# A change to a kernel

A Trainium2 kernel in Tile for eight cores. Each change is traced through the code before it is run; then its result is given, and at the end why.

## The inputs

From the reference program:

~~~python
D_MODEL = 1024
BATCH = 1
SEQ = 1024
DEPTH = 1
GRID_W = 64
CTX_LEN = 256
D_RNN = D_MODEL
LRU_BLOCKS = 8
LRU_BLOCK_W = D_RNN // LRU_BLOCKS
LRU_CONV_W = 4
LRU_CONV_LEFT = 2
LRU_C = 8.0
NA_HEADS = 16
HEAD_DIM = 64
D_ATT = NA_HEADS * HEAD_DIM
NA_ROWS = 8
NA_COLS = 16
ROPE_BASE = 10000.0
D_FF = ((8 * D_MODEL // 3 + 127) // 128) * 128
FFN_CONV_W = 3
FFN_CONV_LEFT = 1
N_MOD = 6
EPS = 1e-6
NEG_INF = -1e30
IN_SPLITS = (D_RNN, D_RNN + D_ATT, D_RNN + 2 * D_ATT, 2 * D_RNN + 2 * D_ATT, 2 * D_RNN + 3 * D_ATT, 2 * D_RNN + 3 * D_ATT + D_MODEL)
IN_COLS = 2 * D_RNN + 3 * D_ATT + 2 * D_MODEL
CTX_KV_COLS = D_RNN + 2 * D_ATT
kernel_name = 'hybrid_rglru_natten_dit_block'
_drawn_inputs = setup_float32
def setup_float32(seed: int = 0) -> dict:
    key = jax.random.key(0)
    ks = jax.random.split(key, 32)
    L = DEPTH
    def nrm(k, shape, scale):
        return jax.random.normal(k, shape, jnp.float32) * scale
    a0 = jax.random.uniform(ks[15], (L, 2, D_RNN), jnp.float32, 0.9, 0.999)
    return {
        'x': nrm(ks[0], (BATCH, SEQ, D_MODEL), 1.0),
        'c': nrm(ks[1], (BATCH, D_MODEL), 1.0),
        'ctx': nrm(ks[2], (BATCH, CTX_LEN, D_MODEL), 1.0),
        'c_ctx': nrm(ks[3], (D_MODEL,), 1.0),
        'w_mod': nrm(ks[4], (L, D_MODEL, N_MOD * D_MODEL), 0.5 * D_MODEL ** -0.5),
        'b_mod': nrm(ks[5], (L, N_MOD * D_MODEL), 0.02),
        'norm_mix_g': 1.0 + nrm(ks[6], (L, D_MODEL), 0.02),
        'norm_ffn_g': 1.0 + nrm(ks[7], (L, D_MODEL), 0.02),
        'w_in': nrm(ks[8], (L, D_MODEL, IN_COLS), D_MODEL ** -0.5),
        'lru_conv_w': nrm(ks[9], (L, LRU_CONV_W, D_RNN), LRU_CONV_W ** -0.5),
        'lru_conv_b': nrm(ks[10], (L, D_RNN), 0.02),
        'lru_wa': nrm(ks[11], (L, 2, LRU_BLOCKS, LRU_BLOCK_W, LRU_BLOCK_W), LRU_BLOCK_W ** -0.5),
        'lru_ba': nrm(ks[12], (L, 2, D_RNN), 0.02),
        'lru_wx': nrm(ks[13], (L, 2, LRU_BLOCKS, LRU_BLOCK_W, LRU_BLOCK_W), LRU_BLOCK_W ** -0.5),
        'lru_bx': nrm(ks[14], (L, 2, D_RNN), 0.02),
        'lru_lambda': jnp.log(a0) - jnp.log1p(-a0),
        'q_norm_g': 1.0 + nrm(ks[16], (L, HEAD_DIM), 0.02),
        'k_norm_g': 1.0 + nrm(ks[17], (L, HEAD_DIM), 0.02),
        'na_rpb': nrm(ks[18], (L, NA_HEADS, 2 * NA_ROWS - 1, 2 * NA_COLS - 1), 0.1),
        'w_rnn_out': nrm(ks[19], (L, D_RNN, D_MODEL), D_RNN ** -0.5),
        'w_na_out': nrm(ks[20], (L, D_ATT, D_MODEL), D_ATT ** -0.5),
        'w_out': nrm(ks[21], (L, D_MODEL, D_MODEL), D_MODEL ** -0.5),
        'w_up': nrm(ks[22], (L, D_MODEL, 2 * D_FF), D_MODEL ** -0.5),
        'ffn_conv_w': nrm(ks[23], (L, FFN_CONV_W, 2 * D_FF), FFN_CONV_W ** -0.5),
        'ffn_conv_b': nrm(ks[24], (L, 2 * D_FF), 0.02),
        'w_down': nrm(ks[25], (L, D_FF, D_MODEL), D_FF ** -0.5),
    }
def setup_float32(seed=0):
    import zlib
    import numpy as np
    out = dict(_drawn_inputs(seed))
    spreads = {}
    factors = {'ctx': 4.167,
     'norm_mix_g': 8.0,
     'norm_ffn_g': 8.0,
     'lru_conv_b': 5.432,
     'lru_ba': 8.0,
     'lru_bx': 8.0,
     'q_norm_g': 8.0,
     'k_norm_g': 8.0,
     'na_rpb': 39.143,
     'ffn_conv_b': 8.0}
    for name, (base, spread) in spreads.items():
        noise = np.random.default_rng([zlib.crc32(name.encode()), seed]).standard_normal(out[name].shape)
        drawn = base * np.exp(spread * noise) if base else spread * noise
        out[name] = __import__('jax').numpy.asarray(drawn.astype(out[name].dtype))
    for name, factor in factors.items():
        out[name] = (out[name] * factor).astype(out[name].dtype)
    return out
def setup_inputs():
    return {k: jnp.asarray(v).astype(jnp.bfloat16) for k, v in setup_float32(0).items()}
~~~

## The kernel

This version passes the check below. Parts that the changes do not touch are left out, as marked.

~~~python
import numpy as np
import ml_dtypes
from concourse import mybir, bass
from concourse.libnrt import get_dma_mask_from_physical, logical_to_physical_core_id, PhysicalAddress
A = mybir.AluOpType
AF = mybir.ActivationFunctionType
AX = mybir.AxisListType
BF = mybir.dt.bfloat16
F32 = mybir.dt.float32
ALL = ("core_a", "core_b", "hbm")
EPS = 1e-6
NWARM = 20
BIG = 1e30
def input_shard_spec():
    return {
        "x": (None, ALL, None),
        "c": (None, ALL),
        "ctx": (None, ALL, None),
        "c_ctx": (ALL,),
        "w_mod": (None, ALL, None),
        "lru_conv_w": (None, None, ALL),
        "lru_conv_b": (None, ALL),
# ... lines 23 to 30 left out
class Mem:
    def __init__(self, pool):
        self.pool = pool
        self.placed = []
        self.plan = {}
    def decl(self, name, shape, dt, t0, t1):
        n = 1
        for s in shape[1:]:
            n *= s
        size = n * (4 if dt == F32 else 2)
        size = (size + 63) // 64 * 64
        self.plan[name] = [shape, dt, size, t0, t1, None]
    def _pack(self, order):
        placed, top = [], 0
        for name in order:
# ... lines 46 to 69 left out
    def get(self, name):
        shape, dt, size, t0, t1, off = self.plan[name]
        return self.pool.tile(shape, dt, offset=off, name=name)
def kernel(tc, ins, outs):
    nc = tc.nc
    out = outs[0]
    G = [list(range(8))]
    V, S, P_, T = nc.vector, nc.scalar, nc.gpsimd, nc.tensor
# ... lines 78 to 103 left out
    with tc.sbuf_pool(name="sb", bufs=1) as pool, \
# ... lines 105 to 107 left out
         tc.tile_pool(name="dr", bufs=1, space=bass.MemoryType.DRAM) as dpool:
        M = Mem(pool)
        D = M.decl
        END = 9
# ... lines 112 to 196 left out
        NEARLY = 3
# ... lines 198 to 224 left out
        def g(name):
            if name not in t:
                t[name] = M.get(name)
            return t[name]
        SYNC = mybir.DependencyInfo(mybir.DependencyClass.Sync, mybir.DependencyReason.DATA)
        NOSYNC = mybir.DependencyInfo(mybir.DependencyClass.NoSync, mybir.DependencyReason.DATA)
        def after(inst, *others, sync=True):
            for o in others:
                if o is not None:
                    tc.add_manual_dep(inst.ins, o.ins.name, SYNC if sync else NOSYNC, reason="order")
            return inst
        def ld(out_ap, in_ap, *deps, eng=None):
            return after((eng or nc.sync).dma_start(out=out_ap, in_=in_ap), *deps)
        nc.scalar.preload_act_table_set("natural_log_exp_and_others")
        xt, ct, c2, wm1 = g("xt"), g("ct"), g("c2"), g("wm1")
# ... lines 240 to 244 left out
        ld(wm1[:], ins["w_mod"][0][:, 0:2048])
        pid = nc.sync.partition_id()
        hb = pid & 1
        wv = ins["w_in"][0].rearrange("(k p) (s b c) -> p k s b c", p=128, s=7, b=8)
        def ldwin(s, *deps):
            return ld(g(f"win{s}")[:], wv[:, :, s, bass.ds(pid, 1), :].rearrange("p k b c -> p k (b c)"), *deps)
        ldwin(0)
        ld(ct[:], ins["ctx"][0])
        ident, rotm, blkm, onesm = (consts[:, i] for i in range(4))
        pr0, pr1 = g("pr0"), g("pr1")
        def prow(dst, rows, eng=None):
            r = 0
            for name, n in rows:
                if n:
                    src = ins[name][0]
                    src = src.rearrange("(r c) -> r c", c=128) if len(src.shape) == 1 else src
                    ld(dst[r:r + n, :], src, eng=eng)
                    r += n
                else:
                    src = ins[name][:]
                    ld(dst[r:r + 1, :].rearrange("o (a c) -> o a c", a=2), bass.AP(tensor=src.tensor, offset=src.offset, ap=[[64, 1], [0, 2], [1, 64]]), eng=eng)
                    r += 1
        scr = dpool.tile([1, 1088], BF, name="scr")
# ... lines 268 to 276 left out
        for o, n in ((0, 2), (258, 3), (1285, 1)):
            P_.memset(xrp[:, o:o + n], 0.0)
        send1, send2 = g("send1"), g("send2")
        P_.memset(send1[:, 0:1, :, 0:1], 0.0)
        P_.memset(send1[:, 7:8, :, 129:130], 0.0)
        P_.memset(send2[:, 0:1, 0:1], 0.0)
        P_.memset(send2[:, 7:8, 129:130], 0.0)
        P_.tensor_scalar(rp[:, 1], rp[:, 0, ::-1], -1.0, None, A.mult)
        ld(scr[0:1, 17:1071].rearrange("o (r c) -> (o r) c", c=31), rp[:, 1])
        prow(pr1, [("lru_conv_w", 4), ("lru_conv_b", 1), ("lru_ba", 2), ("lru_bx", 2), ("lru_lambda", 2), ("norm_ffn_g", 8)])
        sc, cf, st, sqj = g("sc"), g("cf"), g("st"), g("sqj")
        V.tensor_scalar(cf[:, 0:2], c2[:], -80.0, None, A.max)
        S.activation(cf[:, 2:4], cf[:, 0:2], AF.Exp, scale=-1.0)
        V.tensor_scalar(cf[:, 2:4], cf[:, 2:4], 1.0, None, A.add)
        V.reciprocal(cf[:, 4:6], cf[:, 2:4])
# ... lines 292 to 294 left out
        V.tensor_tensor(st[:, 2:3], st[:, 0:1], st[:, 1:2], A.add)
        S.activation(st[:, 3:4], st[:, 2:3], AF.Ln, scale=1 / 1024, bias=eps[:, 0:1])
        S.activation(st[:, 4:5], st[:, 3:4], AF.Exp, scale=-0.5)
        xs, cst = g("xs"), g("cst")
        V.tensor_scalar(xs[:], xt[:], st[:, 4:5], None, A.mult)
# ... lines 300 to 302 left out
        pm = pB.tile([128, 512], F32, name="pb")
        gates = []
        for half in range(2):
            pt1 = pC.tile([128, 512], BF, name="pc")
            for k in range(4):
                kk = 4 * half + k
                T.transpose(pt1[:, k * 128:(k + 1) * 128], xs[:, kk * 128:(kk + 1) * 128], ident)
            if half == 0:
                i_ = V.tensor_copy(xsd[half][:].rearrange("p k c -> p (k c)"), pt1[:])
            else:
                i_ = S.activation(xsd[half][:].rearrange("p k c -> p (k c)"), pt1[:], AF.Identity)
            gates.append(i_)
        for b in range(16):
            T.matmul(pm[:, 2 * b:2 * b + 2], wm1[:, b * 128:(b + 1) * 128], sc[:], start=True, stop=True)
        V.tensor_copy(mp1[:], pm[:, 0:32])
        S.activation(sqj[0:32], ct[:], AF.Square, accum_out=st[0:32, 5:6])
        S.activation(st[0:32, 6:7], st[0:32, 5:6], AF.Ln, scale=1 / 1024, bias=eps[0:32, 0:1])
        S.activation(st[0:32, 7:8], st[0:32, 6:7], AF.Exp, scale=-0.5)
        V.tensor_scalar(cst[:], ct[:], st[0:32, 7:8], None, A.mult)
        pt2 = pC.tile([128, 512], BF, name="pc")
        for k in range(8):
            T.transpose(pt2[:, k * 32:(k + 1) * 32], cst[:, k * 128:(k + 1) * 128], ident[0:32, 0:32])
        gates.append(V.tensor_copy(xsd[2][:], pt2[:, 0:256].rearrange("p (k c) -> p k c", k=8)))
        par = g("par")
        pc0 = pC.tile([128, 512], BF, name="pc")
        T.transpose(pc0[:, 0:58], pr0[:], ident[0:58, 0:58])
        V.tensor_copy(par[:, 0:58], pc0[:, 0:58])
        with tc.collective(replica_groups=G, shared_outs=[mg1[:], xld[0][:], xld[1][:], xld[2][:]], sems=4) as cc:
# ... lines 331 to 336 left out
            cc.wait_inc(cc.sems[3], incm, acquire=[mg1[:]])
            for i, buf in enumerate(xld):
                cc.wait_inc(cc.sems[i], incs[i], acquire=[buf[:]])
        pw = pB.tile([128, 512], F32, name="pb")
        for _ in range(NWARM):
            T.matmul(pw[:], ident, consts[:].rearrange("p a b -> p (a b)"), start=True, stop=True)
        ldwin(1, gates[2])
        ldwin(4, gates[2])
# ... lines 345 to 353 left out
        ldwin(2, gates[2])
        gw = g("gw")
        ld(gw[:, 0:2], ins["lru_wa"][0].rearrange("d b k j -> k (d b) j"), gates[2])
        ld(gw[:, 2:4], ins["lru_wx"][0].rearrange("d b k j -> k (d b) j"), gates[2])
        ldwin(3, gates[2])
        ldwin(5, gates[2])
# ... lines 360 to 378 left out
        for k in range(8):
            src = xld[k // 4][:, :, k % 4, :]
            dst = xm[k][:, 256:1280].rearrange("p (r c) -> p r c", r=8)
            if k % 4 == 3:
                S.activation(dst, src, AF.Identity, scale=scx[:, k, 0:1], bias=m1[:, k, 0:1])
            else:
                lastxm = V.tensor_scalar(dst, src, scx[:, k, 0:1], m1[:, k, 0:1], A.mult, A.add)
        for k in range(8):
            lastxm = V.tensor_scalar(xm[k][:, 0:256].rearrange("p (r c) -> p r c", r=8), xld[2][:, :, k, :], scx[:, k, 1:2], m1[:, k, 1:2], A.mult, A.add)
        lc = g("lc")
        P_.tensor_scalar(lc[:, 8:9], qg, -0.125, None, A.mult)
        lastpe = [None]
        def proj(s):
            ps = pA.tile([128, 1024], F32, name="pa")
            w = g(f"win{s}")
            for k in range(8):
                for h in range(2):
                    lastpe[0] = T.matmul(ps[:, h * 512:(h + 1) * 512], w[:, k], xm[k][:, 256 + h * 512:256 + (h + 1) * 512], start=k == 0, stop=k == 7)
            return ps
        def projc(s):
            ps = pB.tile([128, 512], F32, name="pb")
            w = g(f"win{s}")
            for k in range(8):
                T.matmul(ps[:, 0:256], w[:, k], xm[k][:, 0:256], start=k == 0, stop=k == 7)
            return ps
        xc = g("xc")
        qp, kp, qr, kr = g("qp"), g("kp"), g("qr"), g("kr")
        last_norm = [None]
        def headnorm(ps, psc, dst, gain):
            sq, rs = g("sq"), g("rs")
            chunks = [(256, 512), (768, 512)] + ([(0, 256)] if psc is not None else [])
            def src(o, n):
                return ps[:, o - 256:o - 256 + n] if o else psc[:, 0:256]
            for o, n in chunks:
                S.activation(sq[:, o:o + n], src(o, n), AF.Square)
            for o, n in chunks:
                pq = pC.tile([128, 512], F32, name="pc")
                T.matmul(pq[:, 0:n], blkm, sq[:, o:o + n], start=True, stop=True)
                S.activation(rs[:, o:o + n], pq[:, 0:n], AF.Ln, bias=eps[:, 0:1])
                last_norm[0] = S.activation(rs[:, o:o + n], rs[:, o:o + n], AF.Exp, scale=-0.5)
            for o, n in chunks:
                od = o if psc is not None else o - 256
                V.scalar_tensor_tensor(dst[:, od:od + n], src(o, n), gain, rs[:, o:o + n], A.mult, A.mult)
                if o:
                    rope(dst[:, od:od + n], kr if psc is not None else qr, o - 256)
        def rope(src, dst, o):
            uw = g("uw")
            sl = slice(o, o + 512)
            V.tensor_tensor(uw[:, 1, sl], src, cs[:, 1, sl], A.mult)
            V.tensor_tensor(uw[:, 0, sl], src, cs[:, 0, sl], A.mult)
            pq = pC.tile([128, 512], F32, name="pc")
            T.matmul(pq[:], rotm, uw[:, 1, sl], start=True, stop=True)
            V.tensor_tensor(dst[:, sl], pq[:], uw[:, 0, sl], A.add)
        ps = proj(0)
        pc1 = pC.tile([128, 512], BF, name="pc")
        after(T.transpose(pc1[:, 0:19], pr1[:], ident[0:19, 0:19]), lastpe[0], sync=False)
        after(V.tensor_copy(par[:, 58:77], pc1[:, 0:19]), lastxm, sync=False)
        z = lc[:, 10:12]
        z2 = lc[:, 12:14]
        V.tensor_scalar(z, lam, -1.0, None, A.mult)
        V.tensor_scalar(z2, lam, -1.0, 0.0, A.mult, A.max)
        V.tensor_tensor(z, z, lam, A.max)
        S.activation(z, z, AF.Exp, scale=-1.0)
        S.activation(z, z, AF.Ln, bias=eps[:, 1:2])
        P_.tensor_tensor(z, z, z2, A.add)
        P_.tensor_scalar(lc[:, 0:2], z, -4.0, None, A.mult)
        P_.tensor_scalar(lc[:, 14:16], z, -8.0, None, A.mult)
        P_.tensor_scalar(lc[:, 4:6], ba, 0.5, None, A.mult)
        P_.tensor_scalar(lc[:, 6:8], bx, 0.5, None, A.mult)
        cdiag = g("cdiag")
        for j in range(4):
            lastcd = P_.tensor_scalar(cdiag[:, j], ident, cw[:, j:j + 1], None, A.mult)
        S.activation(xrp[:, 261:1285], ps[:], AF.Identity)
        ps = projc(0)
# ... lines 453 to 456 left out
        psq = proj(4)
        headnorm(psq, None, qp, lc[:, 8:9])
        def conv(o, n, base):
            pq = pB.tile([128, 512], F32, name="pb")
            for j in range(4):
                T.matmul(pq[:, 0:n], cdiag[:, j], xrp[:, base + j:base + j + n], start=j == 0, stop=j == 3)
            S.activation(xc[:, o:o + n], pq[:, 0:n], AF.Identity, bias=cb)
        for o, n, base in ((0, 256, 0), (256, 512, 259), (768, 512, 771)):
            conv(o, n, base)
        for h in range(2):
            for a in range(2):
                sl = slice(a * 64, a * 64 + 64)
                sel = P_.affine_select(out=braw[sl, h, :, 16:64], in_=braw[sl, h, :, 16:64], pattern=[[0, 14], [-1, 48]],
                                 compare_op=A.is_ge, fill=BIG, base=55, channel_multiplier=-1)
                after(sel, lastcd, sync=False)
                P_.affine_select(out=braw[sl, h, :, 0:48], in_=braw[sl, h, :, 0:48], pattern=[[0, 14], [1, 48]],
                                 compare_op=A.is_ge, fill=BIG, base=-56, channel_multiplier=1)
        tabs = {}
        for r0, j in ((0, 7), (2, 5), (4, 3), (12, 3), (14, 1)):
            for h in range(2):
# ... lines 477 to 484 left out
                else:
# ... lines 486 to 488 left out
                    tabs[r0, h] = tb
        fps = {}
        vv = g("vv")
        wv2 = g("win2")
        def vproj(*tiles):
            ps = pB.tile([128, 512], F32, name="pb")
            for i, tt in enumerate(tiles):
                o = 256 + tt * 128 if tt < 8 else (tt - 8) * 128
                for k in range(8):
                    T.matmul(ps[:, i * 128:(i + 1) * 128], xm[k][:, o:o + 128], wv2[:, k], start=k == 0, stop=k == 7)
            fps["v", tiles[0]] = ps, len(tiles)
        def vout(t0):
            ps, nt = fps["v", t0]
            V.tensor_copy(vv[:, t0:t0 + nt], ps[:, 0:128 * nt].rearrange("p (a b) -> p a b", b=128))
        chain = [gates[2], gates[2]]
        def paced(out_ap, in_ap):
            i_ = ld(out_ap, in_ap, chain[0])
            chain[0] = chain[1]
            chain[1] = i_
            return i_
        wsq = {}
        for nm, key in (("wr", "w_rnn_out"), ("wn", "w_na_out"), ("wo", "w_out")):
            v_ = ins[key][0].rearrange("(k p) n -> p k n", p=128)
            for i in range(4):
                paced(g(f"{nm}{i}")[:], v_[:, 2 * i:2 * i + 2])
                wsq[nm, 2 * i] = (f"{nm}{i}", 0)
                wsq[nm, 2 * i + 1] = (f"{nm}{i}", 1)
        def wmat(nm, k):
            a, b = wsq[nm, k]
            return g(a)[:, b]
        wuv = ins["w_up"][0].rearrange("(k p) (a h f c) -> p k h a (f c)", p=128, a=2, h=2, f=11)
        def load_wu(j):
            n = 2 if j < 5 else 1
            for a in range(2):
                paced(g(f"wu{j}")[:, :, a, 0:128 * n], wuv[:, :, bass.ds(hb, 1), a, 256 * j:256 * j + 128 * n].rearrange("p k h c -> p k (h c)"))
        gx = g("gx")
        mmt = g("mm")
        keep = {}
        CH = ((0, 256), (256, 512), (768, 512))
        gps = {}
        def gate_pe(d, c, which):
            o, n = CH[c]
            pq = pB.tile([128, 512], F32, name="pb")
            T.matmul(pq[:, 0:n], gw[:, d + 2 * which], xc[:, o:o + n], start=True, stop=True)
            gps[d, c, which] = pq
        def gate_act(d, c, which):
            o, n = CH[c]
            dst, b = (g(f"ti{d}"), 6 + d) if which else (g(f"tr{d}"), 4 + d)
            i_ = S.activation(dst[:, o:o + n], gps[d, c, which][:, 0:n], AF.Tanh, scale=0.5, bias=lc[:, b:b + 1])
            if d == 0 and c == 0 and not which:
                after(i_, last_norm[0], sync=False)
        def a_act(d):
            S.activation(g(f"a{d}")[:], g(f"tr{d}")[:], AF.Exp, scale=lc[:, d:d + 1], bias=lc[:, d:d + 1])
        def a2_act(d):
            S.activation(mmt[:, d], g(f"tr{d}")[:], AF.Exp, scale=lc[:, 14 + d:15 + d], bias=lc[:, 14 + d:15 + d])
        def clamp(d):
            V.tensor_scalar(mmt[:, d], mmt[:, d], 1.0, None, A.min)
        def tix(d):
            ti = g(f"ti{d}")
            V.scalar_tensor_tensor(ti[:], ti[:], 1.0, xc[:], A.add, A.mult)
        def root(d):
            S.activation(mmt[:, d], mmt[:, d], AF.Sqrt, bias=eps[:, 2:3], scale=-0.25)
            P_.tensor_tensor(mmt[:, d], mmt[:, d], g(f"ti{d}")[:], A.mult)
        def scan(d):
            tr, ti, a_ = g(f"tr{d}"), g(f"ti{d}"), g(f"a{d}")
            b_ = mmt[:, d]
            if d == 0:
                V.tensor_tensor_scan(tr[:], a_[:], b_, 0.0, A.mult, A.add)
            else:
                V.tensor_tensor_scan(tr[:, 0:256][:, ::-1], a_[:, 0:256][:, ::-1], b_[:, 0:256][:, ::-1], 0.0, A.mult, A.add)
                V.tensor_tensor_scan(tr[:, 256:1280][:, ::-1], a_[:, 256:1280][:, ::-1], b_[:, 256:1280][:, ::-1], tr[:, 0:1], A.mult, A.add)
        def yrnn():
            h0, h1 = g("tr0"), g("tr1")
            P_.tensor_tensor(h0[:, 256:1280], h0[:, 256:1280], h1[:, 256:1280], A.add)
            P_.tensor_tensor(send1[:, :, 0, 1:129], h0[:, 256:1280].rearrange("p (a b) -> p a b", a=8), gx[:].rearrange("p (a b) -> p a b", a=8), A.mult)
            P_.tensor_copy(send1[:, 1:8, 0:1, 0:1], send1[:, 0:7, 0:1, 128:129])
            P_.tensor_copy(send1[:, 0:7, 0:1, 129:130], send1[:, 1:8, 0:1, 1:2])
        def fill_pe(s, h, k0, k1):
            w = g(f"win{s}")
            if k0 == 0:
                fps[s, h] = pC.tile([128, 512], F32, name="pc")
            for k in range(k0, k1):
                T.matmul(fps[s, h][:], w[:, k], xm[k][:, 256 + h * 512:256 + (h + 1) * 512], start=k == 0, stop=k == 7)
        def fill_out(s, h):
            ps = fps[s, h]
            if s == 3:
                V.tensor_copy(gx[:, h * 512:(h + 1) * 512], ps[:])
            else:
                i = 1 if s == 5 else 2
                S.activation(send1[:, 4 * h:4 * h + 4, i, 1:129], ps[:].rearrange("p (a b) -> p a b", a=4), AF.Tanh, scale=0.5)
        def gelu():
            S.activation(gx[:], gx[:], AF.Gelu_apprx_tanh)
        def gatehalo():
            P_.tensor_copy(send1[:, 1:8, 1:3, 0:1], send1[:, 0:7, 1:3, 128:129])
            P_.tensor_copy(send1[:, 0:7, 1:3, 129:130], send1[:, 1:8, 1:3, 1:2])
        xres, m2 = g("xres"), g("m2")
        def mod2a():
            pm = pC.tile([128, 512], F32, name="pc")
            for b in range(32):
                T.matmul(pm[:, b:b + 1], wm2[:, b * 128:(b + 1) * 128], sc[:, 0:1], start=True, stop=True)
            mp2 = g("mp2")
            V.tensor_copy(mp2[:, 0:32], pm[:, 0:32])
            ptr = pB.tile([128, 1024], BF, name="pb")
            for k in range(8):
                T.transpose(ptr[:, k * 128:(k + 1) * 128], xt[:, k * 128:(k + 1) * 128], ident)
            V.tensor_copy(xres[:, :, 1:129], ptr[:].rearrange("p (k c) -> p k c", k=8))
            P_.tensor_copy(mp2[:, 32:40], xres[:, :, 1])
            P_.tensor_copy(mp2[:, 40:48], xres[:, :, 128])
            mg2 = g("mg2")
            with tc.collective(replica_groups=G, shared_outs=[mg2[:]], sems=1) as cc:
                (r,) = cc.sems
                inc = cc.remote_dma_broadcast_einops(mg2[:], mp2[:], remote_sem=r, repeat="R p f -> S p R f")
                cc.wait_inc(r, inc, acquire=[mg2[:]])
        def mod2b():
            mg2, hsel = g("mg2"), g("hsel")
            V.tensor_reduce(m2[:], mg2[:, :, 0:32].rearrange("p r f -> p f r"), AX.X, A.add)
# ... lines 605 to 614 left out
        def mod2c():
            onesf, diag5, mx5 = g("onesf"), g("diag5"), g("mx5")
            P_.memset(onesf[:], 1.0)
            for hh in range(2):
                pq = pC.tile([128, 512], F32, name="pc")
                for k in range(4):
                    kk = hh * 4 + k
                    V.tensor_scalar(diag5[:, kk % 2], ident, m2[:, 24 + kk:25 + kk], None, A.mult)
                    T.matmul(pq[:, k * 128:(k + 1) * 128], onesf[:], diag5[:, kk % 2], start=True, stop=True)
                V.tensor_copy(mx5[:, hh * 512:(hh + 1) * 512], pq[:])
            fpar = g("fpar")
            pf = pC.tile([128, 512], BF, name="pc")
            T.transpose(pf[:, 0:88], fr0[:], ident[0:88, 0:88])
            V.tensor_copy(fpar[:], pf[:, 0:88].rearrange("p (a b) -> p a b", a=4))
        ast, oN = g("ast"), g("oN")
        cnt = [0]
        st_ = {}
        def geo(n):
            i = n // 2
            r0 = 2 * i
            start = min(max(r0 - 4, 0), 8)
            nl = 576 if 4 <= r0 <= 10 else 512
            return i, n % 2, r0, start, nl, nl + 256
        def Sx(n):
            i, h, r0, start, nl, tot = geo(n)
            ps = pA.tile([128, 1024], F32, name="pa")
            hs = slice(64 * h, 64 * h + 64)
            T.matmul(ps[:, 0:512], qr[hs, i * 128:(i + 1) * 128], kr[hs, start * 64:start * 64 + 512], start=True, stop=True)
            if nl > 512:
                T.matmul(ps[:, 512:576], qr[hs, i * 128:(i + 1) * 128], kr[hs, start * 64 + 512:start * 64 + 576], start=True, stop=True)
            T.matmul(ps[:, nl:tot], qp[hs, i * 128:(i + 1) * 128], kp[hs, 0:256], start=True, stop=True)
            st_[n, "s"] = ps
        def TTR(n):
            i, h, r0, start, nl, tot = geo(n)
            V.tensor_tensor_reduce(g(f"sS{n % 3}")[:, 0:tot], st_[n, "s"][:, 0:tot], tabs[r0, h][:, 0:tot], 1.0, BIG, A.add, A.min, ast[:, i, h:h + 1])
        def EXP(n):
            i, h, r0, start, nl, tot = geo(n)
            S.activation(g(f"pP{n % 3}")[:, 0:tot], g(f"sS{n % 3}")[:, 0:tot], AF.Exp, scale=-1.0, bias=ast[:, i, h:h + 1], accum_out=ast[:, i, 2 + h:3 + h])
        def TR(n):
            i, h, r0, start, nl, tot = geo(n)
            pP = g(f"pP{n % 3}")
            ptp = pB.tile([128, 1024], BF, name="pb")
            srcs = [c * 128 for c in range(4)] + [nl, nl + 128]
            for c in range(6):
                T.transpose(ptp[:, c * 128:(c + 1) * 128], pP[:, srcs[c]:srcs[c] + 128], ident)
            if nl > 512:
                T.transpose(ptp[0:64, 768:896], pP[:, 512:576], ident)
            st_[n, "t"] = ptp
        def CP(n):
            i, h, r0, start, nl, tot = geo(n)
            pT, ptp = g(f"pT{n % 3}"), st_[n, "t"]
            if n % 2 and n >= 11:
                S.activation(pT[:, 0:6], ptp[:, 0:768].rearrange("p (a b) -> p a b", b=128), AF.Identity)
            else:
                V.tensor_copy(pT[:, 0:6], ptp[:, 0:768].rearrange("p (a b) -> p a b", b=128))
            if nl > 512:
                V.tensor_copy(pT[0:64, 6], ptp[0:64, 768:896])
        def PV(n):
            i, h, r0, start, nl, tot = geo(n)
            pT = g(f"pT{n % 3}")
            if h == 0:
                st_[i, "o"] = pC.tile([128, 512], F32, name="pc")
            po = st_[i, "o"]
            for _ in range(WARM.get(n, 0)):
                T.matmul(po[:, 192:512], ident, consts[:].rearrange("p a b -> p (a b)")[:, 0:320], start=True, stop=True)
            oh = po[:, h * 64:(h + 1) * 64]
            vs = [start // 2 + c for c in range(4)] + [8, 9]
            for c in range(6):
                T.matmul(oh, pT[:, c], vv[:, vs[c], h * 64:(h + 1) * 64], start=c == 0, stop=(c == 5 and nl == 512))
            if nl > 512:
                T.matmul(oh, pT[0:64, 6], vv[0:64, start // 2 + 4, h * 64:(h + 1) * 64], start=False, stop=True)
        def FINa(i):
            po, col = st_[i, "o"], ast[:, i]
            V.reciprocal(col[:, 4:6], col[:, 2:4])
            V.tensor_tensor(oN[:, i % 2].rearrange("p (h d) -> p h d", h=2), po[:, 0:128].rearrange("p (h d) -> p h d", h=2),
                            col[:, 4:6].unsqueeze(2).broadcast_to([128, 2, 64]), A.mult)
        def FINb(i):
            pot = st_[i, "o"][:, 128:192].bitcast(BF)
            T.transpose(pot, oN[:, i % 2], ident)
            V.tensor_copy(send2[:, i, 1:129], pot)
            if i > 0:
                P_.tensor_copy(send2[:, i, 0:1], send2[:, i - 1, 128:129])
                P_.tensor_copy(send2[:, i - 1, 129:130], send2[:, i, 1:2])
        def a2a1():
            recv1 = g("recv1")
            with tc.collective(replica_groups=G, shared_outs=[recv1[:]], sems=1) as cc:
                (r,) = cc.sems
                inc = cc.remote_dma_broadcast_einops(recv1[:].rearrange("p r a c -> p r (a c)"), send1[:].rearrange("p r a c -> p r (a c)"),
                                                     remote_sem=r, rearrange="R p S f -> S p R f")
                cc.wait_inc(r, inc, acquire=[recv1[:]])
            for j in range(3):
                load_wu(j)
        WARM = {n: 2 for n in range(12, 16)}
        pe_mid = {c + 3 * d: [(gate_pe, d, c, 0)] for d in range(2) for c in range(3)}
        pe_fill = {c + 3 * d: [(gate_pe, d, c, 1)] for d in range(2) for c in range(3)}
        act_mid = {c + 3 * d: [(gate_act, d, c, 0)] for d in range(2) for c in range(3)}
        act_fill = {c + 3 * d + 1: [(gate_act, d, c, 1)] for d in range(2) for c in range(3)}
        def add(tab, n, *items):
            tab.setdefault(n, []).extend(items)
        add(pe_fill, -1, (vproj, 0, 1, 2, 3), (vproj, 8, 9))
        add(pe_fill, 0, (mod2a,))
        add(pe_fill, 2, (vproj, 4, 5, 6, 7))
        add(pe_fill, 1, (fill_pe, 3, 0, 0, 4))
        add(pe_fill, 3, (fill_pe, 3, 0, 4, 8))
        add(pe_fill, 4, (fill_pe, 3, 1, 0, 4))
        add(pe_fill, 5, (fill_pe, 3, 1, 4, 8))
        add(pe_fill, 6, (fill_pe, 5, 0, 0, 4))
        add(pe_fill, 7, (fill_pe, 5, 0, 4, 8))
        add(pe_fill, 8, (fill_pe, 5, 1, 0, 8))
        add(pe_fill, 9, (fill_pe, 6, 0, 0, 4))
        add(pe_fill, 10, (fill_pe, 6, 0, 4, 8))
        add(pe_fill, 11, (fill_pe, 6, 1, 0, 4))
        add(pe_fill, 12, (fill_pe, 6, 1, 4, 8))
        add(act_fill, 4, (a2_act, 0))
        add(act_fill, 6, (a2_act, 1), (a_act, 0))
        add(act_fill, 8, (fill_out, 5, 0))
        add(act_fill, 9, (fill_out, 5, 1))
        add(act_fill, 11, (fill_out, 6, 0))
        add(act_fill, 13, (fill_out, 6, 1), (gatehalo,), (a2a1,))
        dve_mid = {0: [(vout, 0), (vout, 8)], 3: [(vout, 4)]}
        act_late = {7: [(root, 0), (root, 1), (gelu,), (a_act, 1)]}
        dve_early = {4: [(fill_out, 3, 0)], 6: [(fill_out, 3, 1)], 7: [(clamp, 1)]}
        dve_fill = {3: [(tix, 0)], 4: [(clamp, 0)], 6: [(tix, 1)], 7: [(mod2b,)], 8: [(scan, 0)], 9: [(scan, 1), (yrnn,)]}
        def run(tab, n):
            for f, *args in tab.get(n, ()):
                f(*args)
        with tc.manual_schedule(engines={mybir.EngineType.PE, mybir.EngineType.Activation, mybir.EngineType.DVE}):
            Sx(0)
            Sx(1)
            TTR(0)
            EXP(0)
            run(pe_fill, -1)
            for n in range(17):
                run(act_fill, n)
                run(dve_early, n)
                if n + 1 < 16:
                    TTR(n + 1)
                    EXP(n + 1)
                run(act_late, n)
                if n < 16:
                    TR(n)
                run(pe_mid, n)
                run(act_mid, n)
                run(dve_mid, n)
                if n >= 3 and n % 2 == 1:
                    FINb((n - 3) // 2)
                if n + 2 < 16:
                    Sx(n + 2)
                if n < 16:
                    CP(n)
                if n >= 1:
                    PV(n - 1)
                if n >= 2 and n % 2 == 0:
                    FINa(n // 2 - 1)
                run(pe_fill, n)
                run(dve_fill, n)
            FINb(7)
        recv1 = g("recv1")
        for j in range(3, 6):
            load_wu(j)
        og = [g("og0"), g("og1")]
        t1 = g("t1")
        for mm in range(4):
            pr = pB.tile([128, 512], F32, name="pb")
            for q in range(2):
                m = 2 * mm + q
                for k in range(8):
                    T.matmul(pr[:, q * 130:(q + 1) * 130], wmat("wr", k)[:, m * 128:(m + 1) * 128], recv1[:, k, 0], start=k == 0, stop=k == 7)
            V.scalar_tensor_tensor(t1[:, 2 * mm:2 * mm + 2], recv1[:, 2 * mm:2 * mm + 2, 1], 1.0, pr[:, 0:260].rearrange("p (a b) -> p a b", a=2), A.add, A.mult)
        mod2c()
        recv2 = g("recv2")
        with tc.collective(replica_groups=G, shared_outs=[recv2[:]], sems=1) as cc:
            (r,) = cc.sems
            inc = cc.remote_dma_broadcast_einops(recv2[:], send2[:], remote_sem=r, rearrange="R p S f -> S p R f")
            cc.wait_inc(r, inc, acquire=[recv2[:]])
        for nh in range(2):
            P_.memset(og[nh][:], 0.0)
        wdv = ins["w_down"][0].rearrange("(f p) n -> p f n", p=128)
        for j in range(6):
            n = 2 if j < 5 else 1
            paced(g(f"wd{j}")[:, 0:n], wdv[:, 2 * j:2 * j + n, :])
        t2, mgd, x1 = g("t2"), g("mgd"), g("x1")
        for mm in range(4):
            pn = pC.tile([128, 512], F32, name="pc")
            for q in range(2):
                m = 2 * mm + q
                for k in range(8):
                    T.matmul(pn[:, q * 130:(q + 1) * 130], wmat("wn", k)[:, m * 128:(m + 1) * 128], recv2[:, k], start=k == 0, stop=k == 7)
            V.scalar_tensor_tensor(t2[:], recv1[:, 2 * mm:2 * mm + 2, 2], 1.0, pn[:, 0:260].rearrange("p (a b) -> p a b", a=2), A.add, A.mult)
            V.tensor_tensor(mgd[:, 2 * mm:2 * mm + 2], t1[:, 2 * mm:2 * mm + 2], t2[:], A.add)
        x1r = g("x1r")
# ... lines 806 to 808 left out
        for m in range(8):
            pr = pB.tile([128, 512], F32, name="pb")
# ... lines 811 to 814 left out
        pq = pC.tile([128, 512], F32, name="pc")
        for m in range(8):
            T.matmul(pq[:, 0:130], onesm, sq2[:, m], start=m == 0, stop=m == 7)
        after(nc.scalar.preload_act_table_set("natural_log_exp_and_others"), lsq, sync=False)
        S.activation(rs2[:], pq[:, 0:130], AF.Ln, bias=eps[:, 0:1])
        S.activation(rs2[:], rs2[:], AF.Exp, scale=-0.5)
        for m in range(8):
            V.scalar_tensor_tensor(x1r[:, m], x1[:, m], scf[:, m:m + 1], rs2[:], A.mult, A.mult)
            if m % 2:
                V.tensor_scalar(xn2[:, m], x1r[:, m], m2[:, 8 + m:9 + m], None, A.add)
            else:
                S.activation(xn2[:, m], x1r[:, m], AF.Identity, bias=m2[:, 8 + m:9 + m])
            for e in range(2):
                P_.tensor_scalar(xn2[:, m, 129 * e:129 * e + 1], xn2[:, m, 129 * e:129 * e + 1], hmask[:, e:e + 1], None, A.mult)
        x1b, x1t = g("x1b"), g("x1t")
        S.activation(x1b[:], x1[:, :, 1:129], AF.Identity)
        ptx = pB.tile([128, 1024], BF, name="pb")
        for k in range(8):
            T.transpose(ptx[:, k * 128:(k + 1) * 128], x1b[:, k], ident)
        S.activation(x1t[:], ptx[:], AF.Identity)
        prcv, part = g("prcv"), g("part")
# ... lines 836 to 838 left out
        with tc.collective(replica_groups=G, shared_outs=[xnp, prcv[:], og[0][:], og[1][:]], sems=4) as cc:
            def to_partner(dst, src, sem):
                for arm in tc.SwitchCoreId([mybir.EngineType.Pool], n=128):
                    me = arm.logical % 8
                    p1 = PhysicalAddress.from_phys(ph_(arm.logical - me + (me ^ 1)))
                    mk = get_dma_mask_from_physical(arm.pa.phys, p1.phys)
                    n = cc.remote_dma(dst, src, remote_sem=sem, pid=p1.pnc, routing_id=p1.rid, dma_engine_mask=mk)
                    cc.wait_inc(sem, bin(mk).count("1"), acquire=[dst])
            to_partner(xnp, xn2, cc.sems[0])
            NF = 5
            jobs = [(f, 0, 1) for f in range(NF)] + [(f, 1, 1) for f in range(NF)] + [(f, 0, 2) for f in range(NF, 11)]
            for ji, (f, s0, ns) in enumerate(jobs):
# ... lines 851 to 853 left out
                for a in range(2):
                    ph = (pB if a == 0 else pC).tile([128, 512], F32, name="pb" if a == 0 else "pc")
# ... lines 856 to 860 left out
                    fi = f + 11 * a
                    S.activation(cvv, pv[:, :, 0:128], AF.Identity, scale=fpar[:, 0, fi:fi + 1], bias=fpar[:, 3, fi:fi + 1])
                    V.scalar_tensor_tensor(cvv, pv[:, :, 1:129], fpar[:, 1, fi:fi + 1], cvv, A.mult, A.add)
                    V.scalar_tensor_tensor(cvv, pv[:, :, 2:130], fpar[:, 2, fi:fi + 1], cvv, A.mult, A.add)
# ... lines 865 to 868 left out
            def down(slot, pd, nh, last):
                for f in range(11):
                    T.matmul(pd[:, nh * 512:nh * 512 + 512], hT[:, f, slot], g(f"wd{f // 2}")[:, f % 2, nh * 512:nh * 512 + 512],
                             start=f == 0, stop=last and f == 10)
            pd = pA.tile([128, 1024], F32, name="pa")
            down(1, pd, 0, True)
            V.tensor_copy(part[:, 0:512], pd[:, 0:512])
            down(1, pd, 1, True)
            V.tensor_copy(part[:, 512:768], pd[:, 512:768])
            S.activation(part[:, 768:1024], pd[:, 768:1024], AF.Identity)
            to_partner(prcv[:], part[:], cc.sems[1])
            pd = pA.tile([128, 1024], F32, name="pa")
            down(0, pd, 0, False)
            down(0, pd, 1, False)
            for nh in range(2):
                sl = slice(nh * 512, (nh + 1) * 512)
                T.matmul(pd[:, sl], ident, prcv[:, sl], start=False, stop=True)
                V.tensor_tensor(ofp[:, nh], pd[:, sl], mx5[:, sl], A.mult)
                V.tensor_tensor(oo[:, nh], ofp[:, nh], x1t[:, sl], A.add)
# ... lines 888 to 899 left out
        for nh in range(2):
            sl = slice(nh * 512, (nh + 1) * 512)
            nc.sync.dma_start(out=out[0][:, sl].rearrange("(r p) n -> p r n", p=128), in_=og[nh][:])
~~~

## The check

Each version is built for the chip and then run in the instruction-level simulator with its race detector on. The run must end, and the outputs must be finite and agree with the reference within bounds. A version can fail by a data race, a semaphore race, a deadlock, NaN or inf, wrong values, a read of memory that it has not written, or a refusal by the build. The simulator fills memory that was never written with NaN and refuses most reads of bytes that still belong to an earlier tile. Tile gives a tile its slot at its first write; tiles of one tag take their slots in the order in which the code first writes them, while other ready work may be reordered; a deadlock over slots is found when the kernel is built.

## Change 1, to the kernel above

~~~diff
--- before.py
+++ after.py
@@ -526,17 +526,16 @@
         keep = {}
         CH = ((0, 256), (256, 512), (768, 512))
         gps = {}
-        def gate_pe(d, c, which):
-            o, n = CH[c]
-            pq = pB.tile([128, 512], F32, name="pb")
-            T.matmul(pq[:, 0:n], gw[:, d + 2 * which], xc[:, o:o + n], start=True, stop=True)
-            gps[d, c, which] = pq
-        def gate_act(d, c, which):
-            o, n = CH[c]
-            dst, b = (g(f"ti{d}"), 6 + d) if which else (g(f"tr{d}"), 4 + d)
-            i_ = S.activation(dst[:, o:o + n], gps[d, c, which][:, 0:n], AF.Tanh, scale=0.5, bias=lc[:, b:b + 1])
-            if d == 0 and c == 0 and not which:
-                after(i_, last_norm[0], sync=False)
+        def gate_pe(d, c, pp):
+            pq = (pB if pp else pC).tile([128, 512], F32, name="pb" if pp else "pc")
+            for which in range(2):
+                T.matmul(pq[:, which * 256:which * 256 + 256], gw[:, d + 2 * which], xc[:, c * 256:c * 256 + 256], start=True, stop=True)
+            gps[d, c] = pq
+        def gate_act(d, c):
+            for which, dst, b in ((0, g(f"tr{d}"), 4 + d), (1, g(f"ti{d}"), 6 + d)):
+                i_ = S.activation(dst[:, c * 256:c * 256 + 256], gps[d, c][:, which * 256:which * 256 + 256], AF.Tanh, scale=0.5, bias=lc[:, b:b + 1])
+                if d == 0 and c == 0 and not which:
+                    after(i_, last_norm[0], sync=False)
         def a_act(d):
             S.activation(g(f"a{d}")[:], g(f"tr{d}")[:], AF.Exp, scale=lc[:, d:d + 1], bias=lc[:, d:d + 1])
         def a2_act(d):
@@ -563,10 +562,10 @@
             P_.tensor_tensor(send1[:, :, 0, 1:129], h0[:, 256:1280].rearrange("p (a b) -> p a b", a=8), gx[:].rearrange("p (a b) -> p a b", a=8), A.mult)
             P_.tensor_copy(send1[:, 1:8, 0:1, 0:1], send1[:, 0:7, 0:1, 128:129])
             P_.tensor_copy(send1[:, 0:7, 0:1, 129:130], send1[:, 1:8, 0:1, 1:2])
-        def fill_pe(s, h, k0, k1):
+        def fill_pe(s, h, k0, k1, pp=0):
             w = g(f"win{s}")
             if k0 == 0:
-                fps[s, h] = pC.tile([128, 512], F32, name="pc")
+                fps[s, h] = (pB if pp else pC).tile([128, 512], F32, name="pb" if pp else "pc")
             for k in range(k0, k1):
                 T.matmul(fps[s, h][:], w[:, k], xm[k][:, 256 + h * 512:256 + (h + 1) * 512], start=k == 0, stop=k == 7)
         def fill_out(s, h):
@@ -689,9 +688,9 @@
             V.tensor_tensor(oN[:, i % 2].rearrange("p (h d) -> p h d", h=2), po[:, 0:128].rearrange("p (h d) -> p h d", h=2),
                             col[:, 4:6].unsqueeze(2).broadcast_to([128, 2, 64]), A.mult)
         def FINb(i):
-            pot = st_[i, "o"][:, 128:192].bitcast(BF)
-            T.transpose(pot, oN[:, i % 2], ident)
-            V.tensor_copy(send2[:, i, 1:129], pot)
+            T.transpose(st_[i, "o"][:, 128:192].bitcast(BF), oN[:, i % 2], ident)
+        def FINc(i):
+            V.tensor_copy(send2[:, i, 1:129], st_[i, "o"][:, 128:192].bitcast(BF))
             if i > 0:
                 P_.tensor_copy(send2[:, i, 0:1], send2[:, i - 1, 128:129])
                 P_.tensor_copy(send2[:, i - 1, 129:130], send2[:, i, 1:2])
@@ -704,37 +703,35 @@
                 cc.wait_inc(r, inc, acquire=[recv1[:]])
             for j in range(3):
                 load_wu(j)
-        WARM = {n: 2 for n in range(12, 16)}
-        pe_mid = {c + 3 * d: [(gate_pe, d, c, 0)] for d in range(2) for c in range(3)}
-        pe_fill = {c + 3 * d: [(gate_pe, d, c, 1)] for d in range(2) for c in range(3)}
-        act_mid = {c + 3 * d: [(gate_act, d, c, 0)] for d in range(2) for c in range(3)}
-        act_fill = {c + 3 * d + 1: [(gate_act, d, c, 1)] for d in range(2) for c in range(3)}
+        WARM = {n: 2 for n in range(9, 16)}
+        pe_fill, act_fill, dve_fill, dve_mid, act_late = {}, {}, {}, {}, {}
         def add(tab, n, *items):
             tab.setdefault(n, []).extend(items)
+        order = [(d, c) for d in range(2) for c in range(5)]
         add(pe_fill, -1, (vproj, 0, 1, 2, 3), (vproj, 8, 9))
+        add(dve_mid, 0, (vout, 0), (vout, 8))
         add(pe_fill, 0, (mod2a,))
+        for j, (d, c) in enumerate(order):
+            add(pe_fill, j // 2, (gate_pe, d, c, j % 2))
+            add(act_fill, j // 2 + 1, (gate_act, d, c))
         add(pe_fill, 2, (vproj, 4, 5, 6, 7))
-        add(pe_fill, 1, (fill_pe, 3, 0, 0, 4))
-        add(pe_fill, 3, (fill_pe, 3, 0, 4, 8))
-        add(pe_fill, 4, (fill_pe, 3, 1, 0, 4))
-        add(pe_fill, 5, (fill_pe, 3, 1, 4, 8))
-        add(pe_fill, 6, (fill_pe, 5, 0, 0, 4))
-        add(pe_fill, 7, (fill_pe, 5, 0, 4, 8))
-        add(pe_fill, 8, (fill_pe, 5, 1, 0, 8))
-        add(pe_fill, 9, (fill_pe, 6, 0, 0, 4))
-        add(pe_fill, 10, (fill_pe, 6, 0, 4, 8))
-        add(pe_fill, 11, (fill_pe, 6, 1, 0, 4))
-        add(pe_fill, 12, (fill_pe, 6, 1, 4, 8))
+        add(dve_mid, 3, (vout, 4))
+        add(pe_fill, 5, (fill_pe, 3, 0, 0, 8))
+        add(pe_fill, 6, (fill_pe, 3, 1, 0, 8))
+        add(pe_fill, 7, (fill_pe, 5, 0, 0, 8, 1), (fill_pe, 5, 1, 0, 8))
+        add(pe_fill, 8, (fill_pe, 6, 0, 0, 8))
+        add(pe_fill, 9, (fill_pe, 6, 1, 0, 8))
         add(act_fill, 4, (a2_act, 0))
         add(act_fill, 6, (a2_act, 1), (a_act, 0))
-        add(act_fill, 8, (fill_out, 5, 0))
-        add(act_fill, 9, (fill_out, 5, 1))
-        add(act_fill, 11, (fill_out, 6, 0))
-        add(act_fill, 13, (fill_out, 6, 1), (gatehalo,), (a2a1,))
-        dve_mid = {0: [(vout, 0), (vout, 8)], 3: [(vout, 4)]}
-        act_late = {7: [(root, 0), (root, 1), (gelu,), (a_act, 1)]}
-        dve_early = {4: [(fill_out, 3, 0)], 6: [(fill_out, 3, 1)], 7: [(clamp, 1)]}
-        dve_fill = {3: [(tix, 0)], 4: [(clamp, 0)], 6: [(tix, 1)], 7: [(mod2b,)], 8: [(scan, 0)], 9: [(scan, 1), (yrnn,)]}
+        add(act_late, 7, (root, 0), (root, 1), (gelu,), (a_act, 1))
+        add(act_fill, 8, (fill_out, 5, 0), (fill_out, 5, 1))
+        add(act_fill, 9, (fill_out, 6, 0))
+        add(act_fill, 10, (fill_out, 6, 1), (gatehalo,), (a2a1,))
+        add(dve_fill, 4, (tix, 0), (clamp, 0))
+        add(dve_fill, 6, (fill_out, 3, 0), (clamp, 1), (tix, 1))
+        add(dve_mid, 7, (fill_out, 3, 1))
+        add(dve_fill, 7, (mod2b,), (scan, 0))
+        add(dve_fill, 8, (scan, 1), (yrnn,))
         def run(tab, n):
             for f, *args in tab.get(n, ()):
                 f(*args)
@@ -746,22 +743,21 @@
             run(pe_fill, -1)
             for n in range(17):
                 run(act_fill, n)
-                run(dve_early, n)
                 if n + 1 < 16:
                     TTR(n + 1)
                     EXP(n + 1)
                 run(act_late, n)
+                run(dve_mid, n)
                 if n < 16:
                     TR(n)
-                run(pe_mid, n)
-                run(act_mid, n)
-                run(dve_mid, n)
+                if n + 2 < 16:
+                    Sx(n + 2)
                 if n >= 3 and n % 2 == 1:
                     FINb((n - 3) // 2)
-                if n + 2 < 16:
-                    Sx(n + 2)
                 if n < 16:
                     CP(n)
+                if n >= 3 and n % 2 == 1:
+                    FINc((n - 3) // 2)
                 if n >= 1:
                     PV(n - 1)
                 if n >= 2 and n % 2 == 0:
@@ -769,6 +765,7 @@
                 run(pe_fill, n)
                 run(dve_fill, n)
             FINb(7)
+            FINc(7)
         recv1 = g("recv1")
         for j in range(3, 6):
             load_wu(j)
~~~

### Trace

1. Hunks in order.
 - `gate_pe`/`gate_act`: five 256-column chunks per direction. Both gates share one bank, tag pc or pb by `pp`.
 - `fill_pe`: gains `pp`, choosing pb or pc.
 - `FINb` is split. The transpose stays, and `FINc` takes the copy to `send2` and the halo copies.
 - Tables: `WARM` now starts at 9; `pe_mid`, `act_mid` and `dve_early` are gone; `fill_pe` and `fill_out` move to new trips; `fill_out(3,1)` moves to `dve_mid` 7.
 - Loop: `dve_mid` now runs after `act_late` and before `TR`; `Sx` moves before `FINb`; `FINc` follows `CP`.
 - Tail: `FINc(7)` is added.

2. Gate coverage. Chunks c = 0..4 cover 0:256 up to 1024:1280, the whole width that `a_act` and `tix` read. The bank takes columns 0:256 and 256:512 of fp32, exactly 2 KiB. Does the second `start=True` harm the first half? The Trainium skill's PSUM page says that `first_mm` clears bits over the bank but not data, and each group is a single matmul. Nothing accumulates afterwards, so both halves hold. The weight index `d + 2 * which` is unchanged. Destinations and biases match: tr with 4+d for which=0, ti with 6+d for which=1.

3. Slots of pb and pc. The pool lines are left out. Eight banks with two live 2-bank pa tiles leave four, and the old pattern fits two pb and two pc, so two each is assumed.
 - Trip 0: `vproj` takes both pb slots before it, in `pe_fill` -1. `vout` 0 and 8 now precede `TR(0)`, so a slot is free. `mod2a` takes one pc and one pb, gate (0,0) takes pc, and gate (0,1) takes pb after `CP(0)`.
 - Trip 1: `gate_act` reads both gate tiles first. `PV(0)` takes a pc after the `mp2` copy, and gate (0,2) takes the other.
 - Trip 2: gate (0,4) needs a pc while po0 lives until `FINc(0)` in trip 3. Would it be handed po0's slot? Slots come from the free pool at first write, and gate (0,2)'s slot is free after `gate_act(0,2)` at the top of trip 2. There is no cycle.
 - Trip 2 pb: gate (1,0) and `vproj(4..7)` take the slots left by gate (0,3) and `CP(2)`. Both are read in trip 3 before `TR(3)`.

4. Middle trips of pc.
 - Trip 5: `PV(4)` opens po2, and `fill_pe(3,0)` takes the other pc.
 - Trip 6: `fill_pe(3,1)` needs a pc while po2 lives to `FINc(2)` in trip 7 and the (3,0) tile is read only by `add(dve_fill, 6, (fill_out, 3, 0), ...)`, later in the text. Does PE wait on something behind it? DVE reaches that `fill_out` after `TTR(7)`, `CP(6)` and `FINa(2)`. Those need `Sx(7)`, `TR(6)` and `PV(5)`, all ahead of `fill_pe(3,1)` on PE. The wait ends.
 - Trip 7: `fill_out(3,1)` frees one slot and `FINc(2)` the other, so `PV(6)` and `fill_pe(5,1)` fit; `fill_pe(5,0)` takes a pb after `CP(7)`.
 - Trips 8 to 10: each fill is read by `act_fill` at the top of the next trip. The last pair, `FINb(7)` and `FINc(7)`, follows `FINa(7)` at n=16. No deadlock is found.

5. `FINb`/`FINc`. In trip 3, PE transposes into po0 columns 128:192, DVE does `CP(3)`, then `FINc(0)` reads the same view. The tile's tracked write precedes its read, and po0 is released after it. `oN[:, 0]` comes from `FINa(0)` in trip 2 and is next written in trip 6. This is sound.

6. `WARM` from 9. The warm matmuls write columns 192:512 with `start=True`. For n=9 (h=1), head 0's finished columns 0:64 lose bits but keep data, and head 1 begins afterwards with `start=c == 0`. The transpose region 128:192 is untouched.

7. The RG-LRU chain order. `a2_act(0)` in trip 4 follows `gate_act(0,4)` in trip 3. `tix(0)` and `clamp(0)` come in `dve_fill` 4 after it. `a2_act(1)` in trip 6 follows `gate_act(1,4)` in trip 5, and `clamp(1)` and `tix(1)` end trip 6. `root` in `act_late` 7 follows all of these. `scan(0)` in `dve_fill` 7 follows `root(0)` and `a_act(0)`; `scan(1)` in trip 8 follows `a_act(1)`.

8. The gate branch `gx`. Who writes it before `gelu`? `S.activation(gx[:], gx[:], AF.Gelu_apprx_tanh)` covers all 1024 columns and is in `add(act_late, 7, ...)`. Its writers are:
 - `fill_out(3,0)` in `dve_fill` 6, which writes columns 0:512;
 - `fill_out(3,1)` in `add(dve_mid, 7, (fill_out, 3, 1))`, which writes 512:1024.

 Trip 7 executes `run(act_late, n)` and then `run(dve_mid, n)`. So `gelu` is traced before the second half's only writer. Before the change, `dve_early` 6 wrote that half a full trip ahead of `gelu`.

9. Following this through: dependencies come from tile access history in program order. `gelu` therefore gets a read-after-write edge on the first half only. `fill_out(3,1)` becomes a later writer ordered behind `gelu`. No printed line writes columns 512:1024 of `gx` earlier, so ScalarE reads bytes never written under that name, either NaN fill or an earlier tile's bytes. Afterwards `fill_out(3,1)` overwrites them with the projection that never passes through GELU, and `yrnn` multiplies by it.

10. Remaining places. In trip 10, `gatehalo` and `a2a1` follow `fill_out(6,1)` and `yrnn` (trip 8), so `send1` is complete by name. `mod2b` stays in trip 7; its body is partly left out.

11. Weighing. Slots, PSUM sharing and the split final copy hold. The fault in step 8 is certain on every schedule, because the trace order fixes the dependency. The read of the unwritten half of `gx` is met first. If it went unnoticed, the un-GELUed half would still give wrong values. The forecast is a read of unwritten memory at `gelu`.

Verdict before the run: it reads memory that it has not written, or goes out of bounds (chance of passing: 3 in 100).

### Result

The version read memory that it had not written, or went out of bounds.

~~~text
concourse.bass_interp.WorkerFailure: Worker process crashed during simulation: 2 (exit code 1), 3 (exit code 1), 4 (exit code 1), 5 (exit code 1), 6 (exit code 1), 8 (exit code 1)
Worker 2 raised RuntimeError: Attempt to read data for sbuf tensor gx_575 (id: 89) accessed memory that's potentially conflicting with
- wm2_283 (line 72, id: 43)
(The other workers' errors are in this exception's `raised`, and on stderr.)
~~~

## Trying a fix

Step 8 found this fault. The message's `gx_575` (id 89) is the tile whose columns 512:1024 `gelu` reads before `fill_out(3,1)` writes them; those bytes still belong to `wm2_283` (id 43). Running `dve_mid` before `act_late` supplies the missing order.

~~~diff
--- before.py
+++ after.py
@@ -747,6 +747,6 @@
                     TTR(n + 1)
                     EXP(n + 1)
+                run(dve_mid, n)
                 run(act_late, n)
-                run(dve_mid, n)
                 if n < 16:
                     TR(n)
~~~

Both halves of `gx` are now written before `gelu` in the trace. Only trip 7 has entries in both tables, and the order within PE, ACT and DVE is unchanged. The new ACT wait ends: `fill_out(3,1)` needs `fill_pe(3,1)` of trip 6, whose slot is freed by `fill_out(3,0)`. The remaining risk is a fault hidden behind this one, such as `a2a1` three trips earlier over left-out placements. A pass is likely. Chance of passing: 87 in 100.

The patched version passed the check.

The pass confirms the order of the two table calls as the fault. It says nothing of a chip, on which the patched version was not run. The patch cures the fault: GELU takes the full projection. It keeps the whole change; `gelu`, and `a_act(1)` queued behind it on ACT, now wait for trip 7's `fill_out(3,1)`. Listing that call at the end of `dve_fill` 6 would also order it, untested.

## Why change 1 failed

The deciding rule is the check's own: most reads of bytes that still belong to an earlier tile are refused, and `gelu`'s is one of them. Tile derives its waits from the accesses in traced order, so a reader traced before its writer gets no wait for it. In the passing kernel `dve_early` 6 wrote that half before `act_late` 7.

A chip would be harmed too (not run): GELU would take stale bytes, the later `fill_out` would overwrite that half with the raw projection, and `yrnn` would multiply by it.

The trace in hindsight. Steps 8 and 9 decided it, and both hold. Of the two outcomes that step 9 left open, the message settles an earlier tile's bytes.

Step 3 assumed two pb and two pc slots from left-out pool lines. The patched version leaves the order within PE, ACT and DVE as it was and passes, which supports the finding of no deadlock. Step 10 left the body of `mod2b` partly unread and did not weigh what `a2a1` in trip 10 does to left-out placements; the pass shows no second fault in either.

To carry over. When producers or a consumer of a tile are moved between schedule tables, expand the trip where they meet and check that every column range the consumer reads has been written by then, in the order the loop calls the tables.
